# A change to a kernel

A Trainium2 kernel in Tile for eight cores. Each change is traced through the code before it is run; then its result is given, and at the end why.

## The inputs

From the reference program:

~~~python
D_MODEL = 2048
BATCH = 1
SEQ = 256
DEPTH = 2
N_HEADS = 16
HEAD_DIM = 128
N_KV_HEADS = 4
Q_GROUP = N_HEADS // N_KV_HEADS
ATT_WIDTH = N_HEADS * HEAD_DIM
KV_WIDTH = N_KV_HEADS * HEAD_DIM
MOBA_BLOCK = 256
MOBA_TOPK = 3
Q_CHUNK = 128
SWA_WINDOW = 128
SWA_BLOCK = 128
NUM_BUCKETS = 32
MAX_DISTANCE = 128
D_FF = 5504
CONV_WIDTH = 3
N_A_LAYERS = DEPTH // 2
N_B_LAYERS = DEPTH - N_A_LAYERS
ALPHA = (2.0 * DEPTH) ** 0.25
BETA = (8.0 * DEPTH) ** -0.25
LN_EPS = 1e-5
NEG = -1e30
kernel_name = "yoco_moba_swa_convffn_deepnorm"
_drawn_inputs = setup_float32
def setup_float32(seed: int = 0) -> dict:
    key = jax.random.key(0)
    ks = jax.random.split(key, 16)
    f32 = jnp.float32
    nrm = lambda k, shape, s: jax.random.normal(k, shape, f32) * s
    x = nrm(ks[0], (BATCH, SEQ, D_MODEL), 1.0)
    rel_bias = nrm(ks[1], (NUM_BUCKETS, N_HEADS), 0.5)
    qkv_scale = jnp.concatenate([jnp.ones((2 * ATT_WIDTH,), f32), jnp.full((ATT_WIDTH,), BETA, f32)])
    moba_w_qkv = nrm(ks[2], (N_A_LAYERS, D_MODEL, 3 * ATT_WIDTH), D_MODEL ** -0.5) * qkv_scale
    moba_w_o = nrm(ks[3], (N_A_LAYERS, ATT_WIDTH, D_MODEL), BETA * ATT_WIDTH ** -0.5)
    kv_scale = jnp.concatenate([jnp.ones((KV_WIDTH,), f32), jnp.full((KV_WIDTH,), BETA, f32)])
    swa_w_kv = nrm(ks[4], (D_MODEL, 2 * KV_WIDTH), D_MODEL ** -0.5) * kv_scale
    swa_w_q = nrm(ks[5], (N_B_LAYERS, D_MODEL, ATT_WIDTH), D_MODEL ** -0.5)
    swa_sinks = nrm(ks[6], (N_B_LAYERS, N_HEADS), 1.0)
    swa_w_o = nrm(ks[7], (N_B_LAYERS, ATT_WIDTH, D_MODEL), BETA * ATT_WIDTH ** -0.5)
    ffn_w_up = nrm(ks[8], (DEPTH, D_MODEL, 2 * D_FF), D_MODEL ** -0.5)
    ffn_conv_w = nrm(ks[9], (DEPTH, CONV_WIDTH, 2 * D_FF), CONV_WIDTH ** -0.5)
    ffn_conv_b = nrm(ks[10], (DEPTH, 2 * D_FF), 0.01)
    ffn_w_down = nrm(ks[11], (DEPTH, D_FF, D_MODEL), BETA * D_FF ** -0.5)
    ln_g = 1.0 + nrm(ks[12], (DEPTH, 2, D_MODEL), 0.02)
    ln_b = nrm(ks[13], (DEPTH, 2, D_MODEL), 0.02)
    return {"x": x, "rel_bias": rel_bias, "moba_w_qkv": moba_w_qkv, "moba_w_o": moba_w_o,
            "swa_w_kv": swa_w_kv, "swa_w_q": swa_w_q, "swa_sinks": swa_sinks, "swa_w_o": swa_w_o,
            "ffn_w_up": ffn_w_up, "ffn_conv_w": ffn_conv_w, "ffn_conv_b": ffn_conv_b,
            "ffn_w_down": ffn_w_down, "ln_g": ln_g, "ln_b": ln_b}
def setup_float32(seed=0):
    import zlib
    import numpy as np
    out = dict(_drawn_inputs(seed))
    spreads = {}
    factors = {'swa_sinks': 25.728, 'ffn_conv_b': 8.0, 'rel_bias': 2.822, 'swa_w_q': 2.747}
    for name, (base, spread) in spreads.items():
        noise = np.random.default_rng([zlib.crc32(name.encode()), seed]).standard_normal(out[name].shape)
        drawn = base * np.exp(spread * noise) if base else spread * noise
        out[name] = __import__('jax').numpy.asarray(drawn.astype(out[name].dtype))
    for name, factor in factors.items():
        out[name] = (out[name] * factor).astype(out[name].dtype)
    return out
def setup_inputs():
    return {k: jnp.asarray(v).astype(jnp.bfloat16) for k, v in setup_float32(0).items()}
~~~

## The kernel

This version passes the check below. Lines that stand in the diff are not repeated here, as marked.

~~~python
import math
import ml_dtypes
import numpy as np
import concourse.bass as bass
from concourse import mybir
BF = mybir.dt.bfloat16
F32 = mybir.dt.float32
ACT = mybir.ActivationFunctionType
ALU = mybir.AluOpType
AX = mybir.AxisListType
GROUPS = [list(range(8))]
ALL8 = ("core_a", "core_b", "hbm")
D = 2048
KT = 16
HD = 128
DFF = 5504
CH = 688
ALPHA = 4.0 ** 0.25
EPS = 1e-5
NEG = -1e30
SCALE = HD ** -0.5
NV = 384
def input_shard_spec():
    return {
        "rel_bias": (None, ALL8),
        "moba_w_o": (None, ALL8, None),
        "swa_w_q": (None, None, ALL8),
        "swa_sinks": (None, ALL8),
        "swa_w_o": (None, ALL8, None),
        "ffn_w_down": (None, ALL8, None),
    }
def _bucket(n):
    n = max(n, 0)
    if n < 16:
        return n
    big = 16 + int(np.float32(np.log(np.float32(n) / np.float32(16))) / np.float32(math.log(8.0)) * np.float32(16))
    return min(big, 31)
def _onehot():
    oh = np.zeros((33, 2, NV), np.float32)
    for i in range(NV):
        d = 255 - i
        oh[_bucket(d), :, i] = 1.0
        if d < 0:
            oh[32, :, i] = NEG
        if d >= 128:
            oh[32, 1, i] = NEG
    return oh.astype(ml_dtypes.bfloat16)
def kernel(tc, ins, outs):
    nc = tc.nc
    out = outs[0]
    V, S, T, G = nc.vector, nc.scalar, nc.tensor, nc.gpsimd
    ident_d = nc.inline_tensor(np.eye(128, dtype=np.float32).astype(ml_dtypes.bfloat16), name="ident_d")
    bind = np.zeros((128, 128), np.float32)
    for p in range(128):
        bind[p, p % 16::16] = 1.0 / D
    bind_d = nc.inline_tensor(bind, name="bind_d")
    oh_d = nc.inline_tensor(_onehot(), name="oh_d")
    skew_d = nc.dram_tensor("skew_d", [128, 4 * NV], BF, kind="Internal")
    with (
        tc.sbuf_pool(name="wt", bufs=1) as wt,
        tc.sbuf_pool(name="cst", bufs=1) as cst,
        tc.sbuf_pool(name="act", bufs=2) as sb,
        tc.psum_pool(name="ps", bufs=1) as ps,
    ):
        def up_ps(shape, name, dt=F32):
            return ps.tile(shape, dt, tag="up", bufs=3, name=name)
        def dn_ps(shape, name, dt=F32):
            return ps.tile(shape, dt, tag="dn", bufs=2, name=name)
        def at_ps(shape, name, dt=F32):
# ... lines 70 to 75 stand in the diff
                tc.add_manual_dep(
                    ins_.ins, chain[-4].ins.name,
                    mybir.DependencyInfo(mybir.DependencyClass.Sync, mybir.DependencyReason.DATA),
# ... lines 79 to 85 stand in the diff
        nc.scalar.dma_start(out=ident[:], in_=ident_d[:])
        oh = scr1[0:33, 3072:3072 + 2 * NV].rearrange("p (a n) -> p a n", a=2)
        nc.scalar.dma_start(out=oh, in_=oh_d[:])
        rb = cst.tile([33, 2], BF, name="rb")
        nc.scalar.dma_start(out=rb[0:32, :], in_=ins["rel_bias"][:, :])
        bindt = cst.tile([128, 128], F32, name="bindt")
        nc.scalar.dma_start(out=bindt[:], in_=bind_d[:])
# ... lines 93 to 115 stand in the diff
        for hf in range(2):
            r_ = cst.tile([128, 256], BF, name=f"xres{hf}")
            wload(r_[:], x[0, bass.ds(pid * 16 + hf * 128, 16), :].rearrange("t (c f) -> c t f", c=8))
            hres.append(r_)
        gb = cst.tile([128, 8, 256], BF, name="gb")
        for i in range(4):
# ... lines 122 to 128 stand in the diff
                out=crow[3 * l:3 * l + 3, :, :],
                in_=ins["ffn_conv_w"][l].rearrange("j (g f) -> j g f", g=2)[:, :, bass.ds(pid * CH, CH)],
            )
        nc.sync.dma_start(
            out=crow[6:8, :, :],
            in_=ins["ffn_conv_b"].rearrange("l (g f) -> l g f", g=2)[:, :, bass.ds(pid * CH, CH)],
        )
        def load_up(l):
            g = wt.tile([128, KT, CH], BF, tag=f"ug{l}", name=f"upg{l}")
            v = wt.tile([128, KT, CH], BF, tag=f"uv{l}", name=f"upv{l}")
            src = ins["ffn_w_up"][l].rearrange("(k p) f -> p k f", p=128)
# ... lines 140 to 147 stand in the diff
            src = ins["ffn_w_down"][l]
            for k in range(4):
# ... lines 150 to 156 stand in the diff
        wup[0] = load_up(0)
        wdn[0] = load_down(0)
# ... lines 159 to 247 stand in the diff
                    T.matmul(vp[:], lhsT=src(l, hf, k), rhs=wv0[:, k, :], start=k == 0, stop=k == KT - 1)
                else:
                    T.matmul(vp[:], lhsT=wkv1[:, 1, k, :], rhs=src(l, hf, k), start=k == 0, stop=k == KT - 1)
            if l == 0:
                S.copy(vts[l][:, hf, :], vp[:])
# ... lines 253 to 265 stand in the diff
            L = sb.tile([128, 2, 257], F32, tag="L", bufs=1, name="L")
            V.scalar_tensor_tensor(L[:, :, 0:nk], sp[:], SCALE, biast[:, 2 * l:2 * l + 2, 256 - nk:256], ALU.mult, ALU.add)
            if ext:
                V.tensor_copy(L[:, :, nk:nk + 1], sink[:].unsqueeze(2))
            nmx = sb.tile([128, 2], F32, tag="nmx", name="nmx")
            V.tensor_reduce(nmx[:], L[:, :, 0:nk + ext], AX.X, ALU.max, negate=True)
            P = sb.tile([128, 2, 257], BF, tag="P", name="P")
            sm = sb.tile([128, 2], F32, tag="sm", name="sm")
            for h in range(2):
                S.activation(P[:, h, 0:nk + ext], L[:, h, 0:nk + ext], ACT.Exp, bias=nmx[:, h:h + 1], accum_out=sm[:, h:h + 1])
            rs = sb.tile([128, 2], F32, tag="rs", name="rs")
            V.reciprocal(rs[:], sm[:])
# ... lines 278 to 289 stand in the diff
                    v_ = vts[l][:, b, h * 128:(h + 1) * 128] if l == 0 else vts[l][:, b, :]
# ... lines 291 to 322 stand in the diff
            V.tensor_copy(mv[:, 0:2], mp[:])
            V.tensor_tensor(mv[:, 2:3], mv[:, 0:1], mv[:, 0:1], ALU.mult)
# ... lines 325 to 406 stand in the diff
                return ga[0:112, 4, :] if k == 4 else ga[:, k, :]
            def rhs(k, n):
                c = slice(n * 512, (n + 1) * 512)
# ... lines 410 to 432 stand in the diff
~~~

## The check

Each version is built for the chip and then run in the instruction-level simulator with its race detector on. The run must end, and the outputs must be finite and agree with the reference within bounds. A version can fail by a data race, a semaphore race, a deadlock, NaN or inf, wrong values, a read of memory that it has not written, or a refusal by the build. The simulator fills memory that was never written with NaN and refuses most reads of bytes that still belong to an earlier tile. Tile gives a tile its slot at its first write; tiles of one tag take their slots in the order in which the code first writes them, while other ready work may be reordered; a deadlock over slots is found when the kernel is built.

## Change 1, to the kernel above

~~~diff
--- before.py
+++ after.py
@@ -70,6 +70,9 @@
             return ps.tile(shape, dt, tag="att", bufs=3, name=name)
         pid = nc.sync.partition_id()
         chain = []
+        late = []
+        cum = [0.0]
+        eta = {}
         def wload(o, i):
             ins_ = nc.sync.dma_start(out=o, in_=i)
             if len(chain) >= 4:
@@ -79,7 +82,11 @@
                     reason="load pacing",
                 )
             chain.append(ins_)
-            return ins_
+            n = 2
+            for d_ in o.shape:
+                n *= d_
+            cum[0] += n / 0.32e6
+            return 3.6 + cum[0]
         scr0 = wt.tile([128, KT, CH], BF, tag="ug1", name="scr0")[:].rearrange("p k f -> p (k f)")
         scr1 = wt.tile([128, KT, CH], BF, tag="uv1", name="scr1")[:].rearrange("p k f -> p (k f)")
         ident = cst.tile([128, 128], BF, name="ident")
@@ -93,23 +100,23 @@
         x = ins["x"]
         xtok = []
         xa = scr0[:, 0:D]
-        wload(xa[:, 0:1024], x[0, 0:128, 0:1024])
-        wload(xa[:, 1024:2048], x[0, 0:128, 1024:2048])
+        eta["x0a"] = wload(xa[:, 0:1024], x[0, 0:128, 0:1024])
+        eta["x0b"] = wload(xa[:, 1024:2048], x[0, 0:128, 1024:2048])
         xtok.append(xa)
         wqkv = ins["moba_w_qkv"][0].rearrange("(k p) f -> p k f", p=128)
         wq0 = wt.tile([128, KT, 256], BF, tag="wa", name="wq0")
         wk0 = wt.tile([128, KT, 256], BF, tag="wb", name="wk0")
         wv0 = wt.tile([128, KT, 256], BF, tag="wc", name="wv0")
-        for w_, base in ((wq0, 0), (wk0, 2048), (wv0, 4096)):
+        for nm, w_, base in (("q0", wq0, 0), ("k0", wk0, 2048), ("v0", wv0, 4096)):
             for k0 in (0, 8):
-                wload(w_[:, k0:k0 + 8, :], wqkv[:, k0:k0 + 8, bass.ds(pid * 256 + base, 256)])
+                eta[nm] = wload(w_[:, k0:k0 + 8, :], wqkv[:, k0:k0 + 8, bass.ds(pid * 256 + base, 256)])
         xb = scr0[:, D:2 * D]
-        wload(xb, x[0, 128:256, :])
+        eta["x1"] = wload(xb, x[0, 128:256, :])
         xtok.append(xb)
         def load_wo(src, tag, name):
             w = wt.tile([128, 2, D], BF, tag=tag, name=name)
             for h in range(2):
-                wload(w[:, h, :], src[0, h * 128:(h + 1) * 128, :])
+                eta[name] = wload(w[:, h, :], src[0, h * 128:(h + 1) * 128, :])
             return w
         wo0 = load_wo(ins["moba_w_o"], "wo0", "wo0")
         hres = []
@@ -122,7 +129,12 @@
             for j, nm in enumerate(("ln_g", "ln_b")):
                 src = ins[nm][i // 2, i % 2]
                 ap = bass.AP(src.tensor, src.offset, [[256, 8], [0, 16], [1, 256]])
-                nc.scalar.dma_start(out=gb[:, 2 * i + j, :], in_=ap)
+                if i == 0:
+                    wload(gb[:, 2 * i + j, :], ap)
+                else:
+                    late.append((gb[:, 2 * i + j, :], ap))
+        for o_, i_ in late:
+            nc.scalar.dma_start(out=o_, in_=i_)
         crow = scr1[0:8, 0:2 * CH].rearrange("p (a n) -> p a n", a=2)
         for l in range(2):
             nc.sync.dma_start(
@@ -140,8 +152,8 @@
             for c0, cn, ks in ((0, 256, 8), (256, 432, 4)):
                 for w_, base in ((g, 0), (v, DFF)):
                     for k0 in range(0, KT, ks):
-                        wload(w_[:, k0:k0 + ks, c0:c0 + cn], src[:, k0:k0 + ks, bass.ds(pid * CH + base + c0, cn)])
-            return g, v
+                        eta[f"u{l}_{c0}"] = wload(w_[:, k0:k0 + ks, c0:c0 + cn], src[:, k0:k0 + ks, bass.ds(pid * CH + base + c0, cn)])
+            return g, v, wt.tile([128, KT, 128], BF, tag="wr", name=f"rem{l}")
         def load_down(l):
             a = wt.tile([128, 4, D], BF, tag="ug0" if l else "dn0a", name=f"dna{l}")
             b = wt.tile([128, 2, D], BF, tag="uv0" if l else "wc", name=f"dnb{l}")
@@ -150,7 +162,7 @@
                 wload(a[:, k, :], src[k * 128:(k + 1) * 128, :])
             wload(b[0:112, 0, :], src[512:624, :])
             nc.gpsimd.memset(b[0:64, 1, :], 0.0)
-            wload(b[64:128, 1, :], src[624:688, :])
+            eta[f"d{l}"] = wload(b[64:128, 1, :], src[624:688, :])
             return a, b
         wup = [None, None]
         wdn = [None, None]
@@ -159,89 +171,99 @@
         wq1 = wt.tile([128, KT, 256], BF, tag="wa", name="wq1")
         sq = ins["swa_w_q"][0].rearrange("(k p) f -> p k f", p=128)
         for k0 in (0, 8):
-            wload(wq1[:, k0:k0 + 8, :], sq[:, k0:k0 + 8, :])
+            eta["q1"] = wload(wq1[:, k0:k0 + 8, :], sq[:, k0:k0 + 8, :])
         wkv1 = wt.tile([128, 2, KT, HD], BF, tag="wb", name="wkv1")
         skv = ins["swa_w_kv"].rearrange("(k p) f -> p k f", p=128)
         kvh = pid // 2
         for j in range(2):
-            wload(wkv1[:, j, :, :], skv[:, :, bass.ds(kvh * HD + j * 512, HD)])
+            eta["kv1"] = wload(wkv1[:, j, :, :], skv[:, :, bass.ds(kvh * HD + j * 512, HD)])
         wo1 = load_wo(ins["swa_w_o"], "wo0", "wo1")
         wup[1] = load_up(1)
         wdn[1] = load_down(1)
         sink = cst.tile([128, 2], BF, name="sink")
         nc.scalar.dma_start(out=sink[:], in_=ins["swa_sinks"].broadcast_to([128, 2]))
-        V.memset(rb[32:33, :], 1.0)
         rbx = cst.tile([33, 2, 128], BF, name="rbx")
-        V.tensor_copy(rbx[:], rb[:].unsqueeze(2).broadcast_to([33, 2, 128]))
         vrep = scr1[:, 1536:1536 + 4 * NV].rearrange("p (a n) -> p a n", a=4)
-        for l in range(2):
-            for h in range(2):
-                p_ = at_ps([128, NV], "vps")
-                T.matmul(p_[:], lhsT=rbx[:, h, :], rhs=oh[:, l, :], start=True, stop=True)
-                V.tensor_copy(vrep[:, 2 * l + h, :], p_[:])
-        nc.scalar.dma_start(out=skew_d[:, :], in_=vrep.rearrange("p a b -> p (a b)"))
         biast = cst.tile([128, 4, 256], BF, name="biast")
-        for q in range(4):
-            ap = bass.AP(skew_d[:, :].tensor, 127 + q * NV, [[4 * NV - 1, 128], [1, 256]])
-            nc.scalar.dma_start(out=biast[:, q, :], in_=ap)
         scal = cst.tile([128, 11, 8], F32, name="scal")
-        cps = at_ps([128, 11, 8], "cps", BF)
-        for s in range(10):
-            gi, ti = divmod(s, 5)
-            n = 112 if ti == 4 else 128
-            T.transpose(cps[0:n, s, :], crow[:, gi, ti * 128:ti * 128 + n], ident[0:8, 0:8])
-        for gi in range(2):
-            T.transpose(cps[64 * gi:64 * gi + 64, 10, :], crow[:, gi, 624:688], ident[0:8, 0:8])
-        for s0, s1, n in ((0, 4, 128), (4, 5, 112), (5, 9, 128), (9, 10, 112), (10, 11, 128)):
-            V.tensor_copy(scal[0:n, s0:s1, :], cps[0:n, s0:s1, :])
         mhalf = cst.tile([128, 1], F32, name="mhalf")
-        V.memset(mhalf[:], -0.5)
         recv = [cst.tile([128, 8, 256], BF, name=f"recv{h}") for h in range(2)]
         hT = [cst.tile([128, 8, 256], BF, name=f"hT{h}") for h in range(2)]
-        fin = hT
         qTs = [cst.tile([128, 2, 128], BF, name=f"qT{h}") for h in range(2)]
         kTs = [cst.tile([128, 2, 256], BF, name="kT0"), cst.tile([128, 1, 256], BF, name="kT1")]
         vts = [cst.tile([128, 2, 256], BF, name="vt0"), cst.tile([128, 2, 128], BF, name="vt1")]
         ubuf = [cst.tile([128, 11, 130], BF, name=f"ub{h}") for h in range(2)]
         gact = [cst.tile([128, 6, 128], BF, name=f"ga{h}") for h in range(2)]
-        V.memset(ubuf[0][:, :, 0:2], 0.0)
-        for h in range(2):
-            V.memset(gact[h][:], 0.0)
-        V.memset(ubuf[0][:, 4, :], 0.0)
-        V.memset(ubuf[0][:, 9, :], 0.0)
-        xT = []
-        def make_xT(hf):
-            t = scr0[:, (2 + hf) * D:(3 + hf) * D].rearrange("p (k t) -> p k t", k=KT)
-            for b in range(2):
-                p_ = up_ps([128, 8, 128], "xtp", BF)
-                for j in range(8):
-                    k = b * 8 + j
-                    T.transpose(p_[:, j, :], xtok[hf][:, k * 128:(k + 1) * 128], ident[:])
-                if b == 0:
-                    V.tensor_copy(t[:, 0:8, :], p_[:])
-                else:
-                    S.copy(t[:, 8:16, :], p_[:])
-            xT.append(t)
+        xT = [scr0[:, (2 + h) * D:(3 + h) * D].rearrange("p (k t) -> p k t", k=KT) for h in range(2)]
+        U = 0.064
+        def g_setup():
+            yield 0, 0, 0
+            V.memset(rb[32:33, :], 1.0)
+            V.memset(mhalf[:], -0.5)
+            V.memset(ubuf[0][:, :, 0:2], 0.0)
+            for h in range(2):
+                G.memset(gact[h][:], 0.0)
+            V.tensor_copy(rbx[:], rb[:].unsqueeze(2).broadcast_to([33, 2, 128]))
+            yield 0, 1.2, 4.5
+            for l in range(2):
+                for h in range(2):
+                    p_ = at_ps([128, NV], "vps")
+                    T.matmul(p_[:], lhsT=rbx[:, h, :], rhs=oh[:, l, :], start=True, stop=True)
+                    V.tensor_copy(vrep[:, 2 * l + h, :], p_[:])
+            nc.scalar.dma_start(out=skew_d[:, :], in_=vrep.rearrange("p a b -> p (a b)"))
+            for q in range(4):
+                ap = bass.AP(skew_d[:, :].tensor, 127 + q * NV, [[4 * NV - 1, 128], [1, 256]])
+                nc.scalar.dma_start(out=biast[:, q, :], in_=ap)
+            yield 0, 1.0, eta["wo0"] + 1.5
+            cps = at_ps([128, 11, 8], "cps", BF)
+            for i in range(5):
+                n = 112 if i == 4 else 128
+                for gi in range(2):
+                    T.transpose(cps[0:n, 2 * i + gi, :], crow[:, gi, i * 128:i * 128 + n], ident[0:8, 0:8])
+            for gi in range(2):
+                T.transpose(cps[64 * gi:64 * gi + 64, 10, :], crow[:, gi, 624:688], ident[0:8, 0:8])
+            for s0, s1, n in ((0, 8, 128), (8, 10, 112), (10, 11, 128)):
+                V.tensor_copy(scal[0:n, s0:s1, :], cps[0:n, s0:s1, :])
+            for l in range(2):
+                yield 0, 0, eta[f"u{l}_256"] + (3.0 if l == 0 else 0)
+                g, v, rm = wup[l]
+                while l > 0 and not ("up", 0, 1) in done:
+                    yield 1.0, 0, 0
+                V.tensor_copy(rm[:, :, 0:64], g[:, :, 624:688])
+                V.tensor_copy(rm[:, :, 64:128], v[:, :, 624:688])
         def src(l, hf, k):
             if l == 0:
                 return xT[hf][:, k, :]
             return hT[hf][:, :, k * 16:(k + 1) * 16]
         def ksrc(hf, k):
             return hT[hf][:, :, k * 16:(k + 1) * 16]
-        def proj(l, hf):
+        done = set()
+        def g_xT(hf):
+            for b in range(2):
+                yield 0, 8 * U, eta["x0a" if b == 0 else "x0b"] if hf == 0 else eta["x1"]
+                p_ = up_ps([128, 8, 128], "xtp", BF)
+                for j in range(8):
+                    k = b * 8 + j
+                    T.transpose(p_[:, j, :], xtok[hf][:, k * 128:(k + 1) * 128], ident[:])
+                V.tensor_copy(xT[hf][:, b * 8:b * 8 + 4, :], p_[:, 0:4, :])
+                S.copy(xT[hf][:, b * 8 + 4:b * 8 + 8, :], p_[:, 4:8, :])
+        def g_proj(l, hf):
             wq = wq0 if l == 0 else wq1
             nk = 2 if l == 0 else 1
             qp = at_ps([128, 2, 128], "qp")
             for h in range(2):
+                yield 0, 16 * U, eta[f"q{l}"]
                 for k in range(KT):
                     T.matmul(qp[:, h, :], lhsT=wq[:, k, h * 128:(h + 1) * 128], rhs=src(l, hf, k), start=k == 0, stop=k == KT - 1)
             S.copy(qTs[hf][:], qp[:])
             kp = at_ps([128, nk, 128], "kp")
             for h in range(nk):
+                yield 0, 16 * U, eta["k0" if l == 0 else "kv1"]
                 for k in range(KT):
                     w_ = wk0[:, k, h * 128:(h + 1) * 128] if l == 0 else wkv1[:, 0, k, :]
                     T.matmul(kp[:, h, :], lhsT=w_, rhs=src(l, hf, k), start=k == 0, stop=k == KT - 1)
             V.tensor_copy(kTs[l][:, :, hf * 128:(hf + 1) * 128], kp[:])
+            yield 0, 16 * nk * U, eta["v0" if l == 0 else "kv1"]
             vp = at_ps([128, nk * 128], "vp")
             for k in range(KT):
                 if l == 0:
@@ -253,13 +275,15 @@
             else:
                 vT = sb.tile([128, 128], BF, tag="vT", name="vT")
                 S.copy(vT[:], vp[:])
-                vtp = at_ps([128, 128], "vtp", BF)
-                T.transpose(vtp[:], vT[:], ident[:])
-                V.tensor_copy(vts[l][:, hf, :], vtp[:])
-        def attn(l, hf):
+                vT_[hf] = vT
+        vT_ = [None, None]
+        def g_attn(l, hf, res):
             nb = hf + 1
             nk = nb * 128
             ext = l
+            if hf:
+                assert ("v", l, 0) in done
+            yield 0, 0.1 * nb, 0
             sp = at_ps([128, 2, nk], "sp")
             for h in range(2):
                 T.matmul(sp[:, h, :], lhsT=qTs[hf][:, h, :], rhs=kTs[l][:, h if l == 0 else 0, 0:nk], start=True, stop=True)
@@ -278,12 +302,20 @@
             P2 = sb.tile([128, 2, 256], BF, tag="P2", name="P2")
             for h in range(2):
                 V.tensor_scalar(P2[:, h, 0:nk], P[:, h, 0:nk], rs[:, h:h + 1], None, ALU.mult)
+            if l == 1:
+                yield 0.3, 0.06, 0
+                vtp = at_ps([128, 128], "vtp", BF)
+                T.transpose(vtp[:], vT_[hf][:], ident[:])
+                V.tensor_copy(vts[l][:, hf, :], vtp[:])
+            done.add(("v", l, hf))
+            yield 2.3 + 0.4 * nb, 0.1 * nb, 0
             tp = at_ps([128, 2, nb, 128], "tp", BF)
             for h in range(2):
                 for b in range(nb):
                     T.transpose(tp[:, h, b, :], P2[:, h, b * 128:(b + 1) * 128], ident[:])
             PT = sb.tile([128, 2, 2, 128], BF, tag="PT", name="PT")
             V.tensor_copy(PT[:, :, 0:nb, :], tp[:])
+            yield 0.6, 0.1 * nb, 0
             op = at_ps([128, 2, 128], "op")
             for h in range(2):
                 for b in range(nb):
@@ -291,32 +323,40 @@
                     T.matmul(op[:, h, :], lhsT=v_, rhs=PT[:, h, b, :], start=b == 0, stop=b == nb - 1)
             oT = sb.tile([128, 2, 128], BF, tag="oT", name="oT")
             S.copy(oT[:], op[:])
-            return oT
-        def contract(cc, sem, hf, lhs, rhs, nkt):
+            res.append(oT)
+        def g_contract(cc, sem, hf, lhs, rhs, ks, e, w0):
             part = sb.tile([128, D], BF, tag="big", name="part")
             inc = 0
             for n in range(4):
+                yield w0 if n == 0 else 0, 4 * len(ks) * U, e
                 p_ = dn_ps([128, 512], "dnp")
-                for k in range(nkt):
-                    T.matmul(p_[:], lhsT=lhs(k), rhs=rhs(k, n), start=k == 0, stop=k == nkt - 1)
-                if n % 2 == 0:
-                    S.copy(part[:, n * 512:(n + 1) * 512], p_[:])
-                else:
-                    V.tensor_copy(part[:, n * 512:(n + 1) * 512], p_[:])
+                for k in ks:
+                    T.matmul(p_[:], lhsT=lhs(k), rhs=rhs(k, n), start=k == ks[0], stop=k == ks[-1])
+                b0 = n * 512
+                S.copy(part[:, b0:b0 + 256], p_[:, 0:256])
+                V.tensor_copy(part[:, b0 + 256:b0 + 512], p_[:, 256:512])
+                if n % 2:
                     c = n // 2
                     inc += cc.remote_dma_broadcast_einops(
                         recv[hf][64 * c:64 * c + 64], part[:, c * 1024:(c + 1) * 1024], remote_sem=sem,
                         rearrange="R (S t) (c f) -> S (c t) R f", sizes=dict(c=4),
                     )
             cc.wait_inc(sem, inc, acquire=[recv[hf][:]])
-        def norm(cc, sem, hf, ln, last):
+        def g_norm(cc, sem, hf, ln, last):
+            yield 2.9, 0, 0
+            rv = recv[hf]
+            t4 = sb.tile([128, 4, 256], BF, tag="t4", bufs=1, name="t4")
+            V.tensor_tensor(t4[:], rv[:, 0:4, :], rv[:, 4:8, :], ALU.add)
+            t2 = sb.tile([128, 2, 256], BF, tag="t2", bufs=1, name="t2")
+            V.tensor_tensor(t2[:], t4[:, 0:2, :], t4[:, 2:4, :], ALU.add)
             red = sb.tile([128, 256], F32, tag="red", bufs=1, name="red")
-            V.tensor_reduce(red[:], recv[hf][:].rearrange("p r f -> p f r"), AX.X, ALU.add)
-            y = sb.tile([128, 256], F32, tag="y", bufs=1, name="y")
+            V.tensor_tensor(red[:], t2[:, 0, :], t2[:, 1, :], ALU.add)
+            y = sb.tile([128, 256], F32, tag="y", name="y")
             st = sb.tile([128, 2], F32, tag="st", name="st")
             V.scalar_tensor_tensor(y[:], hres[hf][:], ALPHA, red[:], ALU.mult, ALU.add, accum_out=st[:, 0:1])
             sqj = sb.tile([128, 256], BF, tag="sqj", bufs=1, name="sqj")
             S.activation(sqj[:], y[:], ACT.Square, accum_out=st[:, 1:2])
+            yield 2.2, 0.1, 0
             mp = at_ps([128, 2], "mp")
             T.matmul(mp[:], lhsT=bindt[:], rhs=st[:], start=True, stop=True)
             mv = sb.tile([128, 4], F32, tag="mv", name="mv")
@@ -325,82 +365,74 @@
             V.scalar_tensor_tensor(mv[:, 3:4], mv[:, 1:2], EPS, mv[:, 2:3], ALU.add, ALU.subtract)
             rstd = sb.tile([128, 1], F32, tag="rstd", name="rstd")
             G.tensor_tensor(rstd[:], mv[:, 3:4], mhalf[:], ALU.pow)
-            t1 = sb.tile([128, 256], F32, tag="t1", bufs=1, name="t1")
-            V.tensor_scalar(t1[:], y[:], mv[:, 0:1], rstd[:], ALU.subtract, ALU.mult)
-            t2 = t1
-            V.tensor_tensor(t2[:], t1[:], gb[:, 2 * ln, :], ALU.mult)
+            z = sb.tile([128, 256], F32, tag="z", name="z")
+            V.scalar_tensor_tensor(z[:], y[:], mv[:, 0:1], gb[:, 2 * ln, :], ALU.subtract, ALU.mult)
             hb = sb.tile([128, 256], BF, tag="hb", name="hb")
-            V.tensor_tensor(hb[:], t2[:], gb[:, 2 * ln + 1, :], ALU.add)
+            V.scalar_tensor_tensor(hb[:], z[:], rstd[:], gb[:, 2 * ln + 1, :], ALU.mult, ALU.add)
             if last:
-                inc = cc.remote_dma_broadcast_einops(fin[hf][:], hb[:], remote_sem=sem, repeat="R p f -> S p R f")
-                cc.wait_inc(sem, inc, acquire=[fin[hf][:]])
+                inc = cc.remote_dma_broadcast_einops(hT[hf][:], hb[:], remote_sem=sem, repeat="R p f -> S p R f")
+                cc.wait_inc(sem, inc, acquire=[hT[hf][:]])
+                yield 4.5, 0, 0
                 for c in range(8):
                     (nc.sync if c % 2 else nc.scalar).dma_start(
                         out=out[0, hf * 128:(hf + 1) * 128, c * 256:(c + 1) * 256].rearrange("(r t) f -> t r f", t=16),
-                        in_=fin[hf][16 * c:16 * c + 16],
+                        in_=hT[hf][16 * c:16 * c + 16],
                     )
                 return
-            hf32 = sb.tile([128, 256], F32, tag=f"hr{hf}", bufs=1, name="hf32")
-            G.tensor_tensor(hf32[:], t2[:], gb[:, 2 * ln + 1, :], ALU.add)
-            hres[hf] = hf32
+            yield 1.9, 0.15, 0
             tp = at_ps([128, 2, 128], "ltp", BF)
             for j in range(2):
                 T.transpose(tp[:, j, :], hb[:, j * 128:(j + 1) * 128], ident[:])
             snd = sb.tile([128, 256], BF, tag="snd", name="snd")
-            V.tensor_copy(
-                snd[:].rearrange("p (c j t) -> p j c t", c=8, j=2),
-                tp[:].rearrange("p j (c t) -> p j c t", c=8),
-            )
+            sv = snd[:].rearrange("p (c j t) -> p j c t", c=8, j=2)
+            tv = tp[:].rearrange("p j (c t) -> p j c t", c=8)
+            V.tensor_copy(sv[:, 0], tv[:, 0])
+            S.copy(sv[:, 1], tv[:, 1])
             inc = cc.remote_dma_broadcast_einops(hT[hf][:], snd[:], remote_sem=sem, repeat="R p f -> S p R f")
             cc.wait_inc(sem, inc, acquire=[hT[hf][:]])
-        def ffn_up(l, hf):
-            g, v = wup[l]
+            hf32 = sb.tile([128, 256], F32, tag=f"hr{hf}", bufs=1, name="hf32")
+            V.scalar_tensor_tensor(hf32[:], z[:], rstd[:], gb[:, 2 * ln + 1, :], ALU.mult, ALU.add)
+            hres[hf] = hf32
+            yield 3.0, 0, 0
+        def g_up(l, hf):
+            g, v, rm = wup[l]
             ub = ubuf[hf]
             ga = gact[hf]
-            wc = lambda s, j, n=128, p0=0: scal[p0:p0 + n, s, 3 * l + j:3 * l + j + 1]
-            bc = lambda s, n=128, p0=0: scal[p0:p0 + n, s, 6 + l:7 + l]
-            if hf == 1:
-                V.tensor_copy(ub[:, :, 0:2], ubuf[0][:, :, 128:130])
-            for grp in ((0, 5, 1, 6), (2, 7, 3, 8), (4, 9, 10)):
-                p_ = up_ps([128, 4, 128], "upp")
-                for i, s in enumerate(grp):
-                    w_ = g if s < 5 else v
-                    ti = s % 5
-                    n = 112 if ti == 4 else 128
+            wc = lambda s, j, n: scal[0:n, s, 3 * l + j:3 * l + j + 1]
+            bc = lambda s, n: scal[0:n, s, 6 + l:7 + l]
+            for i in (0, 1, 2, 3, 5, 4):
+                n = 112 if i == 4 else 128
+                slots = (2 * i, 2 * i + 1) if i < 5 else (10,)
+                p_ = up_ps([128, 2, 128], "upp")
+                for j, s in enumerate(slots):
+                    yield 0, 16 * U, eta[f"u{l}_0"] if i < 2 else eta[f"u{l}_256"] + (0.7 if i == 5 else 0)
                     for k in range(KT):
-                        if s == 10:
-                            lh = None
-                        else:
-                            lh = w_[:, k, ti * 128:ti * 128 + n]
-                        if s == 10:
-                            T.matmul(p_[0:64, i, :], lhsT=g[:, k, 624:688], rhs=ksrc(hf, k), start=k == 0, stop=k == KT - 1)
-                        else:
-                            T.matmul(p_[0:n, i, :], lhsT=lh, rhs=ksrc(hf, k), start=k == 0, stop=k == KT - 1)
-                    if s == 10:
-                        for k in range(KT):
-                            T.matmul(p_[64:128, i, :], lhsT=v[:, k, 624:688], rhs=ksrc(hf, k), start=k == 0, stop=k == KT - 1)
-                for i, s in enumerate(grp):
-                    n = 112 if s in (4, 9) else 128
-                    S.copy(ub[0:n, s, 2:130], p_[0:n, i, :])
-                cv = {}
-                for s in grp:
-                    n = 112 if s in (4, 9) else 128
-                    t = sb.tile([128, 128], BF, tag=f"cv{s}", bufs=1, name=f"cv{s}")
-                    V.tensor_scalar(t[0:n], ub[0:n, s, 2:130], wc(s, 2, n), bc(s, n), ALU.mult, ALU.add)
+                        lh = rm[:, k, :] if i == 5 else (g, v)[j][:, k, i * 128:i * 128 + n]
+                        T.matmul(p_[0:n, j, :], lhsT=lh, rhs=ksrc(hf, k), start=k == 0, stop=k == KT - 1)
+                s0, s1 = slots[0], slots[-1] + 1
+                if hf == 1:
+                    assert ("up", l, 0, i) in done
+                    V.tensor_copy(ub[:, s0:s1, 0:2], ubuf[0][:, s0:s1, 128:130])
+                elif l == 1:
+                    assert ("up", 0, 1, i) in done
+                S.copy(ub[0:n, s0:s1, 2:130], p_[0:n, 0:len(slots), :])
+                cv = []
+                for j, s in enumerate(slots):
+                    t = sb.tile([128, 128], BF, tag=f"cv{j}", name="cv")
+                    S.activation(t[0:n], p_[0:n, j, :], ACT.Identity, scale=wc(s, 2, n), bias=bc(s, n))
                     V.scalar_tensor_tensor(t[0:n], ub[0:n, s, 1:129], wc(s, 1, n), t[0:n], ALU.mult, ALU.add)
                     V.scalar_tensor_tensor(t[0:n], ub[0:n, s, 0:128], wc(s, 0, n), t[0:n], ALU.mult, ALU.add)
-                    cv[s] = t
-                for s in grp:
-                    if s == 10:
-                        gl = sb.tile([128, 128], BF, tag="gl", name="gl")
-                        S.activation(gl[64:128], cv[s][0:64], ACT.Gelu_apprx_tanh)
-                        V.tensor_tensor(ga[64:128, 5, :], cv[s][64:128], gl[64:128], ALU.mult)
-                    elif s < 5:
-                        n = 112 if s == 4 else 128
-                        gl = sb.tile([128, 128], BF, tag="gl", name="gl")
-                        S.activation(gl[0:n], cv[s][0:n], ACT.Gelu_apprx_tanh)
-                        V.tensor_tensor(ga[0:n, s, :], cv[s + 5][0:n], gl[0:n], ALU.mult)
-        def ffn_down(cc, sem, l, hf):
+                    cv.append(t)
+                gl = sb.tile([128, 128], BF, tag="gl", name="gl")
+                if i == 5:
+                    S.activation(gl[64:128], cv[0][0:64], ACT.Gelu_apprx_tanh)
+                    V.tensor_tensor(ga[64:128, 5, :], cv[0][64:128], gl[64:128], ALU.mult)
+                else:
+                    S.activation(gl[0:n], cv[0][0:n], ACT.Gelu_apprx_tanh)
+                    V.tensor_tensor(ga[0:n, i, :], cv[1][0:n], gl[0:n], ALU.mult)
+                done.add(("up", l, hf, i))
+            done.add(("up", l, hf))
+        def g_down(cc, sem, l, hf):
             a, b = wdn[l]
             ga = gact[hf]
             def lhs(k):
@@ -410,23 +442,54 @@
                 if k < 4:
                     return a[:, k, c]
                 return b[0:112, 0, c] if k == 4 else b[:, 1, c]
-            contract(cc, sem, hf, lhs, rhs, 6)
-        def wo(cc, sem, l, hf, oT):
+            yield from g_contract(cc, sem, hf, lhs, rhs, (0, 1, 2, 3, 5, 4), eta[f"d{l}"], 1.5)
+        def g_wo(cc, sem, l, hf, oT):
             w = wo0 if l == 0 else wo1
-            contract(cc, sem, hf, lambda k: oT[:, k, :], lambda k, n: w[:, k, n * 512:(n + 1) * 512], 2)
+            yield from g_contract(cc, sem, hf, lambda k: oT[:, k, :], lambda k, n: w[:, k, n * 512:(n + 1) * 512], (0, 1), eta[f"wo{l}"], 0.6)
+        prio = [3, 1, 0]
+        def g_stream(cc, hf, sems):
+            yield from g_xT(hf)
+            for l in range(2):
+                prio[hf] = 5 - hf
+                yield from g_proj(l, hf)
+                res = []
+                yield from g_attn(l, hf, res)
+                yield from g_wo(cc, next(sems), l, hf, res[0])
+                prio[hf] = 7 - hf
+                yield from g_norm(cc, next(sems), hf, 2 * l, False)
+                prio[hf] = 1 - hf
+                yield from g_up(l, hf)
+                prio[hf] = 3 - hf
+                yield from g_down(cc, next(sems), l, hf)
+                prio[hf] = 7 - hf
+                yield from g_norm(cc, next(sems), hf, 2 * l + 1, l == 1)
+        def merge(gens):
+            pe = 0.0
+            pend = []
+            for i, g_ in enumerate(gens):
+                pend.append([i, 0.0, next(g_)])
+            while pend:
+                best = None
+                for p_ in pend:
+                    i, end, (w_, d_, m_) = p_
+                    rdy = max(end + w_, m_)
+                    st_ = max(rdy, pe) if d_ else rdy
+                    key = (max(st_, pe) if st_ <= pe else st_, -prio[i])
+                    if best is None or key < best[0]:
+                        best = (key, p_, st_)
+                _, p_, st_ = best
+                d_ = p_[2][1]
+                if d_:
+                    pe = st_ + d_
+                p_[1] = st_ + d_
+                try:
+                    p_[2] = next(gens[p_[0]])
+                except StopIteration:
+                    pend.remove(p_)
         with tc.collective(
             replica_groups=GROUPS, shared_outs=[t[:] for t in (*recv, *hT)], sems=16
         ) as cc:
-            sems = iter(cc.sems)
-            for l in range(2):
-                for hf in range(2):
-                    if l == 0:
-                        make_xT(hf)
-                    proj(l, hf)
-                    oT = attn(l, hf)
-                    wo(cc, next(sems), l, hf, oT)
-                    norm(cc, next(sems), hf, 2 * l, False)
-                for hf in range(2):
-                    ffn_up(l, hf)
-                    ffn_down(cc, next(sems), l, hf)
-                    norm(cc, next(sems), hf, 2 * l + 1, l == 1)
+            sl = list(cc.sems)
+            E_ = mybir.EngineType
+            with tc.manual_schedule(engines={E_.PE, E_.Activation, E_.DVE, E_.Pool}):
+                merge([g_stream(cc, 0, iter(sl[:8])), g_stream(cc, 1, iter(sl[8:])), g_setup()])
~~~

### Trace

1. The diff, hunk by hunk.
- `wload` now returns `3.6 + cum[0]`, a modelled arrival time in µs, kept in `eta`.
- The x, qkv and wo loads record `eta`; `gb` for `i == 0` moves to the paced sync queue, the rest to `late` on scalar.
- `load_up` also returns a tile `rem{l}`, tag `"wr"`, [128, 16, 128] BF; `load_down` records `eta`.
- The setup work becomes the generator `g_setup`: bias, skew, `cps`, and copies into `rem`.
- xT, projections, attention, contract, norm, up and down become generators.
- g_norm uses an add tree; g_up uses [128, 2, 128] PSUM tiles, six groups, and `rm` for group 5.
- `merge` fixes the code order, under `tc.manual_schedule` for PE, ACT, DVE and Pool.

2. PSUM first. `"up"` 3, `"dn"` 2 and `"att"` 3 make 8 banks. `"upp"` is 2×128×4 = 1024 bytes, `"qp"` 1024, `"sp"` at most 2048, `"xtp"` 8×128×2 = 2048. Each fits one bank.

3. Operands of the new instructions. `G.memset(gact...)` is SBUF only, and so is `G.tensor_tensor(rstd...)`; the Trainium skill bars GpSimd from PSUM and neither touches it. `S.copy(part...)` and `V.tensor_copy(part...)` split one bank between ACT and DVE, two engines reading the same bank, which the Trainium skill's PSUM page calls a collision if simultaneous; Tile serializes a same-bank pair of two engines within a tensor. Closed.

4. Column 10 of `cps`: partitions 0-63 from `gi` 0, 64-127 from `gi` 1. `rm` puts g's 624:688 in columns 0:64 and v's in 64:128, so group 5 output partitions match `scal` slot 10. The slots `2*i+gi` agree with `wc(s, ...)`. Order closed.

5. Who writes `rm`, and is that code issued before group 5's matmuls? The only writers are in `g_setup`: `V.tensor_copy(rm[:, :, 0:64], g[:, :, 624:688])` and its twin, after `yield 0, 0, eta[f"u{l}_256"] + (3.0 if l == 0 else 0)`. The reader is `lh = rm[:, k, :] if i == 5`, after a yield whose time is `eta[...] + 0.7`. No assert links them, so `merge` decides.

6. Arrival times, bytes / 0.32e6. x0a and x0b take 0.819 each: 4.42 and 5.24. Six qkv loads at 1.638: q0 8.51, k0 11.79, v0 15.07. x1 16.71, wo0 19.98. Two hres and two gb loads at 0.205 bring cum to 17.20. Four 256-column up loads (6.55): u0_0 = 27.36. Eight 432-column loads of 1.382: u0_256 = 38.42. So the `rm` copies are due at 41.42.

7. Early rounds of `merge`, with `prio = [3, 1, 0]`. Setup's first piece runs at 0. Stream 0's xT runs 4.42–4.93; setup's bias piece is ready at 4.5, key 4.93 against 5.24, so it runs to 6.13. Stream 0: xT to 6.64, q from 8.51 to 10.56, k from 11.79 to 13.84, v from 15.07 to 17.12, scores to 17.22. Stream 1: xT to 18.25, q to 20.29. Stream 0: transposes at 20.29, output product at 21.42 after stream 1's first k piece. Stream 1's second k ends at 22.54. Stream 0's wo runs 22.54–24.59, and its norm is due at 27.49.

8. Stream 1's v ends at 26.64, scores at 26.84, next due at 29.94. Setup's `cps` piece (ready 21.48) gets this gap and ends at 27.84; setup now waits for 41.42. Stream 0's norm pieces: 27.49, 29.69–29.79, then 31.69 taken at 32.05–32.20, and its last yield ends at 35.2. Stream 1's wo ends at 33.74, its norm due at 36.64.

9. Stream 0 sets `prio[hf] = 1 - hf`, that is 1, and enters g_up at 35.2. Pieces of 1.024: groups 0 and 1 run to 39.30 (stream 1's norm takes a zero-length turn between). Stream 1's 0.1 piece ends at 39.40. Group 2 runs to 41.44, past u0_256 = 38.42. Stream 1's 0.15 piece ends at 41.59, and its next is due at 44.59.

10. Does setup get its turn now? Its `st_` is 41.42, below `pe` = 41.59, so its key is `(41.59, 0)`. Stream 0's group 3 has `st_ = max(rdy, pe)` = 41.59, key `(41.59, -1)`. The first parts are the same `pe`; -1 < 0, so stream 0 wins. At 42.62 and again at 43.64 the tie repeats. At 43.64 stream 0's pending piece is group 5, `j` = 0, with m = 39.12: key `(43.64, -1)` against setup's `(43.64, 0)`, stream 1 at 44.59. Stream 0 wins, and group 5's sixteen matmuls are emitted.

11. Could rounding change it? The tied quantity is the same variable `pe` on both sides, so equality is exact. While stream 0 has PE work ready without a gap, a prio-0 item that is late can never go ahead of it. Between group 2 and group 5 stream 0 has `w_` = 0 and all times past, so there is no gap. Setup would have needed a gap after 41.42 and before group 5; group 2 starts at 39.40, so none exists. Thus `rem0` is read with no writer before it in code order. Dependencies follow trace order, so the later copy can only be ordered after the read; PE's order is also fixed by `manual_schedule`.

12. Other places, briefly. `rem1` reuses the one `"wr"` slot; its copies wait for `("up", 0, 1) in done`, after both halves read `rem0`, so that reuse has a line. The `done` asserts for `("v", 0, 0)` hold at 26.64. In g_up, ubuf columns 0:2 of half 1 come from half 0 of the same group, guarded by an assert. `rb` rows 0 to 31 and `oh` come from scalar DMAs issued earlier in code, and row 32 of `rb` from the memset ahead of its read in `g_setup`. `hres` is rewritten after `z`, whose tag has two slots. These close.

13. The one fault found follows from host-side arithmetic, so it holds on every schedule: the group 5 matmuls of layer 0, half 0 read `rem0` before `g_setup` writes it. The tile then has no written bytes (and no slot yet by first write), so the expected report is a read of unwritten memory. NaN on the way, or a refusal by the builder, are the nearest alternatives.

Verdict before the run: it reads memory that it has not written, or goes out of bounds (chance of passing: 8 in 100).

### Result

The version read memory that it had not written, or went out of bounds.

~~~text
concourse.bass_interp.WorkerFailure: Worker process crashed during simulation: 1 (exit code 1), 2 (exit code 1), 3 (exit code 1), 4 (exit code 1), 5 (exit code 1), 7 (exit code 1), 8 (exit code 1)
Worker 1 raised RuntimeError: Attempt to read data for sbuf tensor rem0_162 (id: 20) accessed memory that's uninitialized
(The other workers' errors are in this exception's `raised`, and on stderr.)
~~~

## Trying a fix

Steps 10 and 11: `rem0_162` is layer 0's `rem0`, read by group 5 before `g_setup` writes it. The repair tried here is an emission-order guard. The dropped `ubuf` memsets leave a like slip: half 1's copy reads unwritten partitions 112 to 127 of slots 8 and 9; both are mended.

~~~diff
--- before.py
+++ after.py
@@ -232,4 +232,5 @@
                 V.tensor_copy(rm[:, :, 0:64], g[:, :, 624:688])
                 V.tensor_copy(rm[:, :, 64:128], v[:, :, 624:688])
+                done.add(("rem", l))
         def src(l, hf, k):
             if l == 0:
@@ -404,4 +405,6 @@
                 n = 112 if i == 4 else 128
                 slots = (2 * i, 2 * i + 1) if i < 5 else (10,)
+                while i == 5 and ("rem", l) not in done:
+                    yield 0.01, 0, 0
                 p_ = up_ps([128, 2, 128], "upp")
                 for j, s in enumerate(slots):
@@ -413,5 +416,5 @@
                 if hf == 1:
                     assert ("up", l, 0, i) in done
-                    V.tensor_copy(ub[:, s0:s1, 0:2], ubuf[0][:, s0:s1, 128:130])
+                    V.tensor_copy(ub[0:n, s0:s1, 0:2], ubuf[0][0:n, s0:s1, 128:130])
                 elif l == 1:
                     assert ("up", 0, 1, i) in done
~~~

At 43.64 stream 0 now polls for 43.65, so setup's key of 43.64 wins and both copies precede group 5. Layer 1 has the same guard; its setup waits only for stream 1's layer 0, so no cycle forms. The halo copy covers only the 112 written partitions of group 4. No tile is added. The main risk is a further fault in the large rewrite that the first read hid. Chance of passing: 77 in 100.

The patched version passed the check.

The pass confirms that the two edits together are enough. The halo hunk was not tested alone, and the patched version was not run on a chip. The patch cures the order: groups 5 and 4 of a stream are emitted only after the `rem` copies of their layer. Setup for layer 1 does not wait "only for stream 1's layer 0": it also waits for `eta["u1_256"]`. A memset of slots 8 and 9 of `ubuf[0]` could replace the halo hunk.

## Why change 1 failed

The rule is Tile's: dependencies follow code order, so a read must stand after its write in the order that `merge` emits. The kernel before the change read `g[:, k, 624:688]` and `v[:, k, 624:688]` directly and had no `rem`. A chip would be harmed as well: the matmuls would multiply leftover SBUF bytes as weights.

The trace in hindsight. The trace's forecast was right, and by the real cause; steps 5, 10 and 11 decided it.

Step 12 is false in "ubuf columns 0:2 of half 1 come from half 0 of the same group, guarded by an assert", closed as safe. The assert guards the order, not the rows. For group 4, half 0 writes only `ub[0:n, s0:s1, 2:130]` with n = 112, while the copy takes all 128 rows of slots 8 and 9. The memsets of slots 4 and 9, which held group 4 before the change, protected these rows and were removed. The patched version limits the copy to `0:n`. No run showed this fault or tested its mend alone. A chip would not suffer, since those rows are never used in a result.

Step 10's "42.62" is 42.61. The other merge times drift by at most 0.01 and alter no comparison.

To carry over. When a host-side scheduler interleaves generators by modelled times, check that each buffer's writer is emitted before its reader, by a wait on a flag, an assert, shared code order or a trace of the merge itself; modelled times and priorities do not ensure it unless they are worked through. Where a memset is removed, recheck every read of bytes that only it wrote, such as full-partition copies of partly written slots.
